# A change to a kernel

A Trainium2 kernel in raw Bass. Each change is traced through the code before it is run; then its result is given, and at the end why.

## The inputs

From the reference program:

~~~python
D_MODEL = 1024
BATCH = 1
SEQ = 512
DEPTH = 2
HEAD_DIM = 64
DIFF_W = (D_MODEL * 3 // 8)
DELTA_W = (D_MODEL * 3 // 8)
CONV_CH = D_MODEL - DIFF_W - DELTA_W
DIFF_HEADS = DIFF_W // HEAD_DIM
DIFF_DIM = HEAD_DIM // 2
DELTA_HEADS = DELTA_W // HEAD_DIM
CONV_WIDTH = 31
SHORT_CONV = 3
CHUNK = 64
Q_BLOCK = 128
D_FF = 4 * D_MODEL
IN_W = 2 * CONV_CH + 3 * DIFF_W + 4 * DELTA_W + 4 * DELTA_HEADS
NORM_EPS = 1e-6
N_EVEN = (DEPTH + 1) // 2
N_ODD = DEPTH // 2
MIX_WIDTH = 1024
A_GROUPS = 4
A_GROUP_DIM = 128
A_WIDTH = A_GROUPS * A_GROUP_DIM
CHUNK_2 = 128
SGU_LN_EPS = 1e-5
B_HEADS = 8
B_HEAD_DIM = 64
B_WIDTH = B_HEADS * B_HEAD_DIM
DECAY_LORA = 64
ICLR_LORA = 64
GATE_LORA = 128
B_IN = 3 * B_WIDTH + DECAY_LORA + ICLR_LORA + GATE_LORA
RWKV_GN_EPS = 64e-5
IN0 = 2 * A_WIDTH + B_IN
C_HEADS = 8
C_KV_HEADS = 2
C_GROUP = C_HEADS // C_KV_HEADS
C_HEAD_DIM = 64
C_WIDTH = C_HEADS * C_HEAD_DIM
KV_WIDTH = C_KV_HEADS * C_HEAD_DIM
N_BRANCH = 3
CMP_LEN = 32
SLC_BLK = 64
def setup_inputs(seed=0):
    out = dict(first_inputs(seed))
    for name, value in second_inputs(seed + 1).items():
        if name != "x":
            out[name + "_2"] = value
    return out
def setup_inputs(seed=0):
    import zlib
    import numpy as np
    out = dict(_drawn_inputs(seed))
    spreads = {}
    factors = {'conv_ln_b': 3.538,
     'sgu_ln_b_2': 8.0,
     'rwkv_w2_2': 6.028,
     'rwkv_gn_b_2': 7.045,
     'nsa_cmp_pos_k_2': 8.0,
     'nsa_cmp_pos_v_2': 5.627,
     'nsa_cmp_k_w1_2': 3.498,
     'nsa_cmp_k_w2_2': 3.495,
     'moe_router_b_2': 4.997}
    for name, (base, spread) in spreads.items():
        noise = np.random.default_rng([zlib.crc32(name.encode()), seed]).standard_normal(out[name].shape)
        drawn = base * np.exp(spread * noise) if base else spread * noise
        out[name] = jnp.asarray(drawn.astype(out[name].dtype))
    for name, factor in factors.items():
        out[name] = (out[name] * factor).astype(out[name].dtype)
    return out
~~~

## The kernel

This version passes the check below. Parts that the changes do not touch are left out, as marked.

~~~python
from contextlib import ExitStack, contextmanager
import math
import numpy as np
import concourse.bass as bass
from concourse import mybir
F32 = mybir.dt.float32
U32 = mybir.dt.uint32
I32 = mybir.dt.int32
F32R = mybir.dt.float32r
ACT = mybir.ActivationFunctionType
ALU = mybir.AluOpType
AX_X = mybir.AxisListType.X
P = 128
SEQ = 512
D_MODEL = 1024
KD = D_MODEL // P
TT = SEQ // P
DEPTH = 2
HEAD = 64
NORM_EPS = 1e-6
BIG = 1e30
DIFF_W = 384
DIFF_DIM = 32
DIFF_HEADS = DIFF_W // HEAD
DELTA_W = 384
DELTA_HEADS = DELTA_W // HEAD
CONV_CH = D_MODEL - DIFF_W - DELTA_W
CONV_T = CONV_CH // P
# ... lines 29 to 35 stand in the diff
U_CA, U_CG, U_DQ, U_DK, U_GQ, U_GK, U_GV, U_GZ = 0, 2, 4, 7, 10, 13, 16, 19
UT1 = 22
B_HEADS = 8
B_WIDTH = 512
A_WIDTH = 512
A_GROUPS = 4
RW_PAIRS = B_HEADS // 2
# ... lines 43 to 49 left out
C_HEADS = 8
C_KV = 2
# ... lines 52 to 70 left out
BLOCK_TILES = -(-BLOCK // P)
# ... lines 72 to 77 left out
class Columns:
    def __init__(self):
        self.at, self.size = {}, 0
    def add(self, name, n):
        self.at[name] = (self.size, n)
        self.size += n
        return self
    def __call__(self, tensor, name, i=None, n=1):
        first, size = self.at[name]
# ... lines 87 to 89 left out
CONST = Columns()
# ... lines 91 to 101 left out
VEC1 = Columns()
# ... lines 103 to 106 left out
VECE = Columns()
# ... lines 108 to 114 left out
class Steps:
    def __init__(self, engine, sem):
        self.engine, self.sem, self.count, self.open = engine, sem, {}, set()
    def did(self, instruction, sem=None):
        sem = self.sem if sem is None else sem
        self.count[sem] = self.count.get(sem, 0) + 1
        self.open.add(sem)
        return instruction.then_inc(sem, 1)
    def settle(self):
        for sem in [s for s in self.count if s in self.open]:
            self.engine.wait_ge(sem, self.count[sem])
        self.open = set()
@contextmanager
def phase(nc, *names):
    sems = [nc.alloc_semaphore(f"{n}_{nc.next_id()}") for n in names]
    with nc.Block() as block:
        yield (block, *sems)
    nc.clear_and_free_semaphores(sems)
    nc.all_engine_barrier()
@contextmanager
def buffers(nc, **shapes):
    with ExitStack() as stack:
        yield [stack.enter_context(nc.sbuf_tensor(f"{n}_{nc.next_id()}", s, F32)) for n, s in shapes.items()]
class Weights:
    def __init__(self, of_unit, units, tiles, kt):
        self.of_unit, self.units, self.tiles, self.kt = of_unit, units, tiles, kt
        self.size = tiles * kt * P
# ... lines 142 to 147 left out
    def __init__(self, nc, mem, weights, sems):
        self.nc, self.mem, self.weights, self.loaded, self.high_ready = nc, mem, weights, sems[:SLOTS], sems[SLOTS]
# ... lines 150 to 172 left out
def rms_norm(nc, mem, source, gain, out, add_to=None, following=None, vectors=(), ahead=(),
             store=None):
    with buffers(nc, squares=[P, KD, SEQ], scale=[P, SEQ]) as (squares, scale), phase(
            nc, "vectors_loaded", "ahead_loaded", "act_squares", "dve_squares", "sum_ready", "root_ready", "made",
            "stored", "dve_steps", *Primer.SEMS) as (
            block, vectors_loaded, ahead_loaded, act_squares, dve_squares, sum_ready, root_ready, made, stored,
            dve_steps, *primer_sems):
# ... lines 180 to 196 left out
        def _(act):
            for k in range(1, KD, 2):
                nc.scalar.activation(squares[:, k, :], source[:, k, :], ACT.Square).then_inc(act_squares, 1)
            primer.high(act)
            act.wait_ge(sum_ready, 1)
            nc.scalar.activation(scale[:, :], total[:, :], ACT.Sqrt, bias=mem.eps[:, 0:1],
                                 scale=1.0 / D_MODEL).then_inc(root_ready, 1)
        @block.tensor
        def _(pe):
            for k in range(KD):
                pe.wait_ge(act_squares if k % 2 else dve_squares, k // 2 + 1)
                last = nc.tensor.matmul(total[:, :], CONST(mem.const, "ones"), squares[:, k, :],
                                        start=(k == 0), stop=(k == KD - 1))
            last.then_inc(sum_ready, 1)
# ... lines 211 to 232 left out
    with buffers(nc, squares=[P, KD, SEQ], x_squares=[P, KD, SEQ], scale=[P, SEQ], x_scale=[P, SEQ]) as (
            squares, x_squares, scale, x_scale), phase(
            nc, "act_squares", "dve_squares", "sum_ready", "root_ready", "normed", "added", "added_squares",
            "x_sum_ready", "x_root_ready", "dve_steps", *Primer.SEMS) as (
            block, act_squares, dve_squares, sum_ready, root_ready, normed, added, added_squares,
            x_sum_ready, x_root_ready, dve_steps, *primer_sems):
# ... lines 239 to 241 left out
        def _(sp):
            primer.load(sp)
# ... lines 244 to 279 left out
            def add(k):
                dve.wait_ge(normed, k + 1)
                steps.did(nc.vector.tensor_tensor(x[:, k, :], x[:, k, :], branch[:, k, :], ALU.add), added)
# ... lines 283 to 302 left out
def linear(nc, mem, w, parts, evacuate=None, on_vector=False, source=None, gate=None, result=None, primed=0,
           following=None):
    units, tiles, kt, size = w.units, w.tiles, w.kt, w.size
# ... lines 306 to 314 left out
    with ExitStack() as stack:
# ... lines 316 to 321 left out
        gate_ready, gated_high, gated_low = sems[:n_gates], sems[n_gates:2 * n_gates], sems[2 * n_gates:3 * n_gates]
        sems = sems[3 * n_gates:]
        product, taken = sems[:n_banks], sems[n_banks:2 * n_banks]
# ... lines 325 to 340 left out
        def after(engine, sem, i, count=1):
# ... lines 342 to 421 left out
        def _(dve):
# ... lines 423 to 449 left out
            for s in range(min(SLOTS, units)):
# ... lines 451 to 454 left out
                if source is not None and s == 0:
                    for k in range(kt):
                        dve.wait_ge(source_high, k + 1)
                        nc.vector.tensor_tensor(parts[1][:, k, :], source[:, k, :], parts[0][:, k, :],
                                                ALU.subtract).then_inc(source_low, 1)
            rounds(dve, take, rest_of_weights, rest_of_following)
    return SPLIT if split_following else LOADED
def project(nc, mem, w, source, evacuate, on_vector=False, primed=0):
    with parts_of(nc, w.kt) as parts:
        linear(nc, mem, w, parts, evacuate, on_vector, source=source, primed=primed)
def later_units(weights, first, part=slice(None)):
    return lambda u: weights(u + first)[:, part]
def tile_at(tensor, index):
    return tensor[:, bass.ds(index, 1), :].rearrange("p a n -> p (a n)")
# ... lines 469 to 476 left out
def token_major(nc, mem, w, cols, source, out, following):
    with phase(nc, "product", "taken", *Primer.SEMS) as (block, product, taken, *primer_sems):
        primer = Primer(nc, mem, following, primer_sems)
        @block.sync
        def _(sp):
            primer.load(sp)
        @block.tensor
        def _(pe):
            for t in range(TT):
                for k in range(KD):
                    last = nc.tensor.matmul(mem.bank[t][:, 0:cols], source[:, k, t * P:(t + 1) * P],
                                            w[:, k * cols:(k + 1) * cols], start=(k == 0), stop=(k == KD - 1))
                last.then_inc(product, 1)
        @block.vector
        def _(dve):
            primer.low(dve)
        @block.scalar
        def _(act):
            primer.high(act)
            for t in range(TT):
                act.wait_ge(product, t + 1)
                nc.scalar.activation(out[:, t, 0:cols], mem.bank[t][:, 0:cols], ACT.Copy).then_inc(taken, 1)
            act.wait_ge(taken, TT)
class FeedForward:
    def __init__(self, w_up, w_down, hidden_tiles, gate):
        self.gate, self.part = gate, hidden_tiles // 2
        units = self.part // (2 if gate == "relu" else 1)
        width = self.part * P
        self.up = [Weights(later_units(w_up, half * units), units, 2, KD) for half in range(2)]
        self.down = [Weights(later_units(w_down, 0, slice(half * width, (half + 1) * width)), KD, 1, self.part)
                     for half in range(2)]
def feed_forward(nc, mem, ff, first_out, on_vector):
    with parts_of(nc, KD) as parts, parts_of(nc, ff.part) as hidden:
        primed = SPLIT
        for half in range(2):
            primed = linear(nc, mem, ff.up[half], parts, source=None if half else mem.h, gate=ff.gate, result=hidden,
# ... lines 513 to 718 stand in the diff
    per = TT * 2
    with buffers(nc, squares=[P, CONV_T + heads_tiles, SEQ], root=[P, tiles, TT, 2], wide=[P, tiles, TT, P],
                 gate=[P, PAIRS1, SEQ], gain=[P, 2]) as (squares, root, wide, gate, gain), phase(
            nc, "mean_ready", "centred", "squared", "summed", "rooted", "widened", "gated", "spread", "conv_normed",
            "normed", "dve_steps", *Primer.SEMS) as (
# ... lines 724 to 726 left out
        sums, spread_banks = mem.bank[0], mem.bank[1:]
        mean = spread_banks[heads_tiles]
        @block.sync
        def _(sp):
            primer.load(sp)
        @block.scalar
        def _(act):
            for i in range(heads_tiles):
                nc.scalar.activation(squares[:, first + i, :], y[:, first + i, :], ACT.Square).then_inc(squared, 1)
# ... lines 736 to 742 left out
            for part, (at, eps, width) in enumerate([(slice(0, PAIRS1), 1, HEAD), (slice(PAIRS1, heads_tiles), 0, HEAD),
                                                     (slice(heads_tiles, tiles), 1, CONV_CH)]):
                nc.scalar.activation(root[:, at, :, :].rearrange("p i t h -> p (i t h)"),
                                     sums[:, at.start * per:at.stop * per], ACT.Sqrt,
                                     bias=mem.eps[:, eps:eps + 1], scale=1.0 / width).then_inc(rooted, 1)
            for c in range(CONV_T):
                act.wait_ge(conv_normed, c + 1)
                nc.scalar.activation(y[:, c, :], y[:, c, :], ACT.Silu, scale=VEC1(vec, "ln_w", c),
                                     bias=VEC1(vec, "ln_b", c))
        @block.tensor
        def _(pe):
# ... lines 754 to 763 left out
            pe.wait_ge(squared, heads_tiles + CONV_T)
            for t in range(TT):
                at = heads_tiles * per + 2 * t
# ... lines 767 to 770 left out
            pe.wait_ge(centred, CONV_T)
# ... lines 772 to 812 left out
GH = 2 * DELTA_HEADS
# ... lines 814 to 817 left out
    with buffers(nc, conv=[P, n_conv, SEQ], squares=[P, n_norm, SEQ], root=[P, n_norm, TT, 2],
                 wide=[P, n_norm, TT, P], beta=[P, TT, GH], pre=[P, TT, GH], soft=[P, TT, GH], g=[P, TT, GH],
                 rate=[P, GH],
                 run=[P, TT, GH], total=[P, TT, GH]) as (
            conv, squares, root, wide, beta, pre, soft, g, rate, run, total), phase(
            nc, "conv_done", "silued", "squared", "norms_summed", "rooted", "widened", "norms_spread", "normed",
# ... lines 824 to 834 left out
            def take_rows(first, last):
                for n in range(first, last):
                    act.wait_ge(row_ready, n + 1)
                    nc.scalar.activation(rows[:, n, :], row_banks[n % len(row_banks)][:, :], ACT.Copy) \
                        .then_inc(row_taken, 1)
# ... lines 840 to 971 left out
    with buffers(nc, v=[P, SEQ]) as (v,), phase(
            nc, "staged", "turned", "turned_taken", "product", "bounded", "exped", "dve_steps") as (
            block, staged, turned, turned_taken, product, bounded, exped, dve_steps):
# ... lines 975 to 1040 left out
    def __init__(self, nc, rows, hp, b):
        self.nc, self.rows, self.hp, self.b = nc, rows, hp, b
        self.lanes = [slice(0, HEAD), slice(HEAD, 2 * HEAD)]
        self.streams = [(d, par) for d in range(2) for par in range(2)]
# ... lines 1045 to 1061 left out
def invert(nc, mem, neg, turned, upper, late=None, beside=None):
# ... lines 1063 to 1067 left out
    with buffers(nc, joint=[P, count, SEQ]) as (joint,), phase(
            nc, *[f"{w}{n}" for n in range(count) for w in ("flipped", "joined", "grown", "added")],
            "late_product", "late_taken", "rows_exped") as (block, *sems):
        *sems, late_product, late_taken, rows_exped = sems
        flipped, joined, grown, added = sems[0::4], sems[1::4], sems[2::4], sems[3::4]
# ... lines 1073 to 1075 left out
            def _(act):
                beside.scalar(rows_exped)
            @block.gpsimd
            def _(pool):
                beside.gpsimd(pool, rows_exped)
# ... lines 1081 to 1113 left out
                    last = nc.tensor.matmul(mem.bank[2 * n][:, c], neg[:, n, c], CONST(mem.const, "ident"),
                                            start=True, stop=True)
# ... lines 1116 to 1133 left out
    first_tile = CONV_T + PAIRS1
    with buffers(nc, w=[P, 2, SEQ], state=[P, 2, HEAD], fresh=[P, 2, 2, P], o=[P, 2, SEQ]) as (
            w, state, fresh, o), phase(
            nc, "solved", "solved_taken", "passed0", "passed1", "fresh0", "fresh1",
            "out0", "out1", "grown0", "grown1", "state0", "state1", "out_taken0", "out_taken1",
            "dve_steps") as (
            block, solved, solved_taken, passed0, passed1, fresh0, fresh1,
# ... lines 1141 to 1144 left out
        lanes = [slice(0, HEAD), slice(HEAD, 2 * HEAD)]
# ... lines 1146 to 1248 left out
        self.turned = mem.h[:, 4:8, :]
# ... lines 1250 to 1253 left out
        rows = [more[:, i * 2 * SEQ:(i + 1) * 2 * SEQ] for i in range(4)]
# ... lines 1255 to 1257 left out
    with buffers(nc, cols=[P, KINDS, TT, GH], rows=[P, GH, SEQ]) as (cols, rows):
# ... lines 1259 to 1269 left out
    with buffers(nc, mix=[P, A_GROUPS, P], bias=[P, A_GROUPS, P], ln=[P, 2, A_WIDTH], stats=[P, n_stats, 6],
                 moments=[P, n_stats, 2], root=[P, n_stats], shift=[P, n_stats], wa2=[P, B_WIDTH], g2=[P, B_WIDTH]) as (
            mix, bias, ln, stats, moments, root, shift, wa2, g2), phase(
            nc, "loaded", "gelued", "u_ready", "spread", "rooted", "normed", "mixed", "low_rank_loaded", "shifted",
            "inner", "product", "taken", "dve_steps") as (
            block, loaded, gelued, u_ready, spread, rooted, normed, mixed, low_rank_loaded, shifted,
# ... lines 1276 to 1280 left out
        def _(sp):
            sp.dma_start(mix[:, :, :], a["sgu_w"]).then_inc(loaded, 16)
            sp.dma_start(bias[:, :, :], a["sgu_b"].partition_broadcast(P)).then_inc(loaded, 16)
            sp.dma_start(ln[:, :, :], a["sgu_ln"].partition_broadcast(P)).then_inc(loaded, 16)
            sp.dma_start(wa2[:, :], a["wa2"]).then_inc(low_rank_loaded, 16)
            sp.dma_start(g2[:, :], a["g2"]).then_inc(low_rank_loaded, 16)
# ... lines 1287 to 1373 left out
def token_shift(nc, steps, vec, u, change, tiles, signal=None):
    first, n = tiles[0], len(tiles)
    part = u[:, first:first + n, :]
# ... lines 1377 to 1395 left out
        self.turned = mem.h[:, 2:4, :]
class MaskedProducts:
    def __init__(self, nc, mem, b):
        self.nc, self.mem = nc, mem
        self.sets = [(b.alpha, b.beta, "neg_lower_strict", b.neg), (b.kappa, b.alpha, "upper_strict", b.key_past),
                     (b.kappa, b.rho, "upper_in", b.key_seen), (b.beta, b.rho, "upper_in", b.rate_seen)]
        self.masked_groups, self.banks = 2 * (len(self.sets) - 1), 4
        self.groups = self.masked_groups + 1
        assert self.banks + 2 <= self.groups <= LEVELS
        self.key_past, self.v_rows, self.past = b.key_past, b.v_rows, b.past
    def multiply_group(self, bank, i, par):
        left, right, _, _ = self.sets[i]
        lanes = slice(par * HEAD, (par + 1) * HEAD)
# ... lines 1409 to 1413 left out
        _, _, mask, to = self.sets[i]
# ... lines 1415 to 1435 left out
    with buffers(nc, r=[P, SEQ], k=[P, SEQ], kk=[P, SEQ], bk=[P, SEQ], run=[P, SEQ], about=[P, SEQ],
                 up=[P, SEQ], down=[P, SEQ], before=[P, SEQ], squares=[P, SEQ], scale=[P, SEQ]) as (
            r, k, kk, bk, run, about, up, down, before, squares, scale), phase(
            nc, "staged", "kk_ready", "squared", "summed", "rooted", "about_ready", "before_ready", "ups", "factor_ready",
            "bonus_ready", "bonus_summed", "ready", "turned", "rows_taken", "product", "dve_steps") as (
            block, staged, kk_ready, squared, summed, rooted, about_ready, before_ready, ups, factor_ready,
# ... lines 1442 to 1635 left out
        def _(sp):
            primer.load(sp)
# ... lines 1638 to 1656 left out
        def _(act):
            for i in range(RW_PAIRS):
                act.wait_ge(centred, i + 1)
                nc.scalar.activation(squares[:, i, :], y[:, first + i, :], ACT.Square).then_inc(squared, 1)
            act.wait_ge(summed, 1)
            nc.scalar.activation(root[:, :, :, :].rearrange("p i t h -> p (i t h)"), sums[:, 0:RW_PAIRS * per],
                                 ACT.Sqrt, bias=mem.eps[:, 2:3], scale=1.0 / HEAD).then_inc(rooted, 1)
# ... lines 1664 to 1900 left out
        def score_bank(n, branch):
            return mem.bank[2 * (n % 2) + branch]
# ... lines 1903 to 1910 left out
            def take_turned(n):
                h, t = units[n]
                width = (t + 1) * P
                act.wait_ge(transposed, n + 1)
                if n >= 2:
                    act.wait_ge(applied, n - 1)
                for branch in (SLC, WIN):
                    nc.scalar.activation(turned[:, n % 2, branch, 0:width], mem.bank[5 + branch][:, 0:width], ACT.Copy) \
                        .then_inc(taken, 1)
# ... lines 1920 to 2150 left out
        def _(sp):
            sp.dma_start(router[:, :], a["router"]).then_inc(loaded, 16)
            sp.dma_start(bias[:, :], a["router_b"].partition_broadcast(P)).then_inc(loaded, 16)
# ... lines 2154 to 2184 left out
        def _(act):
            for n in range(TT * halves):
                t, half = divmod(n, halves)
                act.wait_ge(turned, n + 1)
                nc.scalar.activation(tokens[:, t, half * SEQ:(half + 1) * SEQ], mem.bank[2 + n % turn_banks][:, :],
                                     ACT.Copy).then_inc(turned_taken, 1)
            act.wait_ge(ranked, 1)
            nc.scalar.activation(part[:, :, 1], part[:, :, 1], ACT.Exp).then_inc(exped, 1)
# ... lines 2193 to 2283 left out
def run_jobs(nc, mem, a, tokens, job_key, job_gate, job_expert, job_count):
# ... lines 2285 to 2290 left out
    with buffers(nc, glu_ring=[P, EXP_SLOTS, glu_size], down_ring=[P, EXP_SLOTS, EXP_T * P], picks=[P, TT, BLOCK],
# ... lines 2292 to 2397 left out
        def _(act):
# ... lines 2399 to 2402 left out
            def gated_rows(j, half):
                for s in range(BLOCK_TILES):
                    n = half * BLOCK_TILES + s
                    act.wait_ge(turned, j * turns + (BLOCK_TILES + n + 1))
                    nc.scalar.activation(rows_high[0:heights[s], s, halves[half]], high[n][0:heights[s], :], ACT.Copy,
                                         scale=slot_gate[0:heights[s], s:s + 1]).then_inc(high_rows, 1)
# ... lines 2409 to 2423 left out
        def _(dve):
# ... lines 2425 to 2432 left out
            def job(j):
# ... lines 2434 to 2444 left out
                for half in range(2):
                    for s in range(BLOCK_TILES):
                        n = half * BLOCK_TILES + s
                        dve.wait_ge(high_rows, j * (2 * BLOCK_TILES) + (n + 1))
                        nc.vector.scalar_tensor_tensor(
                            out=rows_low[0:heights[s], s, halves[half]], in0=high[n][0:heights[s], :],
                            scalar=slot_gate[0:heights[s], s:s + 1], in1=rows_high[0:heights[s], s, halves[half]],
                            op0=ALU.mult, op1=ALU.subtract).then_inc(turned_out, 1)
                for k in range(KD):
                    dve.wait_ge(spread, j * KD + (k + 1))
                    dve.wait_ge(added, j * KD + (k + 1))
                    nc.vector.tensor_tensor(mem.x[:, k, :], mem.x[:, k, :], low[k % EXP_SLOTS][:, :], ALU.add) \
                        .then_inc(added, 1)
            job_loop(dve, job)
class Memory:
    def __init__(self, nc, stack):
        def sb(name, shape):
            return stack.enter_context(nc.sbuf_tensor(name, shape, F32))
# ... lines 2463 to 2469 left out
def load(nc, *pairs):
    with phase(nc, "loaded") as (block, loaded):
        @block.sync
        def _(sp):
            for to, source in pairs:
                sp.dma_start(to, source).then_inc(loaded, 16)
            sp.wait_ge(loaded, 16 * len(pairs))
# ... lines 2477 to 2486 left out
def first_block(nc, mem, a):
    with nc.Fori(0, DEPTH) as l, buffers(nc, vec=[P, VEC1.size]) as (vec,):
        with buffers(nc, y=[P, KD, SEQ], u=[P, UT1, SEQ], tm=[P, TT, TM1],
                     lam=[P, 4 * DIFF_DIM + 2], gates=[P, 2, 2 * DELTA_HEADS]) as (y, u, tm, lam, gates):
            with split_ring(nc, mem):
                w_in = Weights(unit_of(a["w_in1"], l), UT1 // 2, 2, KD)
                with buffers(nc, w_tm=[P, KD * TM1]) as (w_tm,):
                    rms_norm(nc, mem, mem.x, lambda k: VEC1(vec, "pre_mix", k), mem.h,
                             vectors=[(vec[:, :], layer_of(a["vec1"], l))],
                             ahead=[(w_tm[:, :], layer_of(a["w_tm1"], l)),
                                    (lam[:, :], a["lam"][bass.ds(l, 1), :].partition_broadcast(P)),
# ... lines 2498 to 2506 stand in the diff
                mixer_norms(nc, mem, vec, lam, u, y, w_out)
                project(nc, mem, w_out, y, copy_out(nc, mem.h), primed=SPLIT)
        ff = FeedForward(unit_of(a["w_ff1"], l), unit_of(a["w_ff2"], l), D_FF // P, "relu")
        with split_ring(nc, mem):
            add_norm(nc, mem, mem.h, lambda k: VEC1(vec, "post_mix", k), mem.x, lambda k: VEC1(vec, "pre_mlp", k), mem.h,
                     following=ff.up[0])
            feed_forward(nc, mem, ff, lambda half: add_out(nc, mem.h) if half else copy_out(nc, mem.h), bool)
        rms_norm(nc, mem, mem.h, lambda k: VEC1(vec, "post_mlp", k), None, add_to=mem.x)
# ... lines 2515 to 2538 left out
def constants():
# ... lines 2540 to 2568 left out
    put("not_first", np.arange(SEQ)[None, :] % P != 0)
    put("eps", np.array([NORM_EPS, 1e-5, RWKV_GN_EPS, 0.0]))
    m = np.zeros((P, CONSTM.size), np.float32)
    CONSTM(m, "experts")[...] = np.arange(N_EXPERTS)
    CONSTM(m, "experts_upto")[...] = np.tril(np.ones((N_EXPERTS, N_EXPERTS))).reshape(-1)
    CONSTM(m, "jobs")[...] = np.arange(MAX_JOBS + 1)
    CONSTM(m, "job_slots")[...] = BLOCK * np.arange(MAX_JOBS + 1)
    CONSTM(m, "slots")[...] = np.arange(BLOCK)
    levels = np.zeros((P, 2, LEVELS, P), np.float32)
    for n in range(LEVELS):
# ... lines 2579 to 2586 stand in the diff
    rope = np.zeros((P, 2, SEQ), np.float32)
    rope[:, 0, :] = 1
    for p in range(P):
        if d[p] < ROT_DIM:
            rope[p, 0], rope[p, 1] = np.cos(angle[:, d[p] % half]), np.sin(angle[:, d[p] % half])
    return {"const": c, "moe_const": m, "levels": levels, "dist": dist, "rope": rope}
def lay_out(i):
# ... lines 2594 to 2596 left out
    o_dv, o_g, o_b = 2 * CONV_CH + 2 * DIFF_W, 2 * CONV_CH + 3 * DIFF_W, 2 * CONV_CH + 3 * DIFF_W + 4 * DELTA_W
    fm = np.concatenate([w_in[:, :, :o_dv], w_in[:, :, o_g:o_b]], axis=2)
    tm = np.concatenate([w_in[:, :, o_dv:o_g], w_in[:, :, o_b:]], axis=2)
# ... lines 2600 to 2605 left out
    lam = np.zeros((DEPTH, 4 * DIFF_DIM + 2), np.float32)
# ... lines 2607 to 2638 left out
~~~

## The check

Each version is built for the chip and then run in the instruction-level simulator with its race detector on. The run must end, and the outputs must be finite and agree with the reference within bounds. A version can fail by a data race, a semaphore race, a deadlock, NaN or inf, wrong values, a read of memory that it has not written, or a refusal by the build. The simulator fills memory that was never written with NaN and refuses most reads of bytes that still belong to an earlier tile.

## Change 1, to the kernel above

~~~diff
--- before.py
+++ after.py
@@ -29,7 +29,7 @@
 CONV_WIDTH = 31
 SHORT_CONV = 3
 D_FF = 4 * D_MODEL
-assert (CONV_WIDTH - 1) % (DELTA_HEADS // 2) == 0 and DELTA_HEADS == DIFF_HEADS
+assert DELTA_HEADS == DIFF_HEADS
 PAIRS1 = DELTA_HEADS // 2
 GATES1 = 4 * DELTA_HEADS
 TM1 = DIFF_W + GATES1
@@ -513,206 +513,235 @@
                             primed=primed, following=ff.down[half])
             primed = linear(nc, mem, ff.down[half], hidden, first_out(half), on_vector=on_vector(half), primed=primed,
                             following=None if half else ff.up[1])
-def conv_gate(nc, mem, vec, u, padded, y, dist, distances):
+DIST_COLS = 2 * SEQ - P
+CONV_SLOTS = 4
+def diff_attention(nc, mem, vec, lam_rows, u, tm, y, distances):
+    first_tile = CONV_T
     half = CONV_WIDTH // 2
-    with buffers(nc, sig=[P, CONV_T, SEQ]) as (sig,), phase(nc, "gate_ready", "loaded", "dve_steps") as (
-            block, gate_ready, loaded, dve_steps):
+    wide = HEAD + 1
+    units = [(j, t, h) for j in range(PAIRS1) for t in range(TT) for h in range(2)]
+    n_units = len(units)
+    taps = [(i, c) for i in range(1, CONV_WIDTH) for c in range(CONV_T)]
+    with buffers(nc, padded=[P, CONV_T, SEQ + CONV_WIDTH - 1], sig=[P, CONV_T, SEQ], scaled=[P, CONV_SLOTS, SEQ],
+                 raw_dist=[P, DIST_COLS], prod=[P, 2, DIFF_DIM], dots=[P, 4], coef=[P, 1],
+                 values=[P, 2, TT, DIFF_HEADS, wide], probs=[P, 4, SEQ], turned=[P, 4, SEQ],
+                 tops=[P, 2 * n_units], inv=[P, n_units, 2], part=[P, 2, HEAD], rows=[P, 2, P]) as (
+            padded, sig, scaled, raw_dist, prod, dots, coef, values, probs, turned, tops, inv, part, rows), \
+            nc.sbuf_tensor(f"dist_{nc.next_id()}", [P, DIST_COLS], F32R) as dist, \
+            nc.sbuf_tensor(f"slopes_{nc.next_id()}", [P, DIFF_HEADS, P], F32R) as slopes, phase(
+            nc, "loaded", "q_scaled", "gate_ready", "dots_ready", "exps_ready", "coef_ready", "bias_ready",
+            "values_ready", "values_scaled", "padded_ready", "conv_begun", "scaled_ready", "added", "score", "topped",
+            "exped", "turn", "turned_ready", "applied", "inv_ready", "part_ready", "rows_done", "rows_turned",
+            "rows_taken", "dve_steps") as (
+            block, loaded, q_scaled, gate_ready, dots_ready, exps_ready, coef_ready, bias_ready,
+            values_ready, values_scaled, padded_ready, conv_begun, scaled_ready, added, score, topped,
+            exped, turn, turned_ready, applied, inv_ready, part_ready, rows_done, rows_turned,
+            rows_taken, dve_steps):
+        out_bank = mem.bank[7]
+        rows_at = slice(4 * wide, 4 * wide + P)
+        def score_bank(i):
+            return mem.bank[i % 4]
+        def turn_bank(i):
+            return mem.bank[4 + i % 3]
+        def product(n, m):
+            at = (2 * (n % 2) + m) * wide
+            return out_bank[:, at:at + wide]
         @block.sync
         def _(sp):
-            sp.dma_start(dist[:, :, :], distances).then_inc(loaded, 16)
-            sp.wait_ge(loaded, 16)
+            sp.dma_start(raw_dist[:, :], distances).then_inc(loaded, 16)
+        @block.gpsimd
+        def _(pool):
+            pool.wait_ge(conv_begun, CONV_T)
+            for n, (i, c) in enumerate(taps):
+                pool.wait_ge(scaled_ready, n + 1)
+                if n >= CONV_T:
+                    pool.wait_ge(added, n - CONV_T + 1)
+                nc.gpsimd.tensor_tensor(y[:, c, :], y[:, c, :], scaled[:, n % CONV_SLOTS, :], ALU.add).then_inc(added, 1)
         @block.scalar
         def _(act):
+            def scale_query(j):
+                nc.scalar.activation(u[:, U_DQ + j, :], u[:, U_DQ + j, :], ACT.Copy, scale=-DIFF_DIM ** -0.5) \
+                    .then_inc(q_scaled, 1)
+            def exponent(n):
+                for i in (2 * n, 2 * n + 1):
+                    act.wait_ge(topped, i + 1)
+                    if i >= 4:
+                        act.wait_ge(turn, i - 3)
+                    nc.scalar.activation(probs[:, i % 4, :], score_bank(i)[:, :], ACT.Exp, bias=tops[:, i:i + 1],
+                                         scale=-1.0).then_inc(exped, 1)
+            def first_part(n):
+                act.wait_ge(inv_ready, n + 1)
+                if n >= 2:
+                    act.wait_ge(rows_done, n - 1)
+                nc.scalar.activation(part[:, n % 2, :], product(n, 0)[:, 0:HEAD], ACT.Copy, scale=inv[:, n, 0:1]) \
+                    .then_inc(part_ready, 1)
+            def take_rows(g):
+                j, t, _ = units[2 * g]
+                act.wait_ge(rows_turned, g + 1)
+                nc.scalar.activation(y[:, first_tile + j, t * P:(t + 1) * P], out_bank[:, rows_at], ACT.Copy) \
+                    .then_inc(rows_taken, 1)
+            def scale_taps(first, last):
+                for n in range(first, last):
+                    i, c = taps[n]
+                    if n >= CONV_SLOTS:
+                        act.wait_ge(added, n - CONV_SLOTS + 1)
+                    nc.scalar.activation(scaled[:, n % CONV_SLOTS, :], padded[:, c, i:i + SEQ], ACT.Identity,
+                                         scale=VEC1(vec, "conv_w", c * CONV_WIDTH + i)).then_inc(scaled_ready, 1)
+            scale_query(0)
             for c in range(CONV_T):
                 nc.scalar.activation(sig[:, c, :], u[:, U_CG + c, :], ACT.Sigmoid).then_inc(gate_ready, 1)
+            act.wait_ge(dots_ready, 1)
+            nc.scalar.activation(dots[:, 2:4], dots[:, 0:2], ACT.Exp).then_inc(exps_ready, 1)
+            act.wait_ge(coef_ready, 1)
+            nc.scalar.activation(values[:, 1, :, :, 0:HEAD],
+                                 tm[:, :, 0:DIFF_W].rearrange("p t (h e) -> p t h e", h=DIFF_HEADS), ACT.Copy,
+                                 scale=coef[:, 0:1]).then_inc(values_scaled, 1)
+            for j in range(1, PAIRS1):
+                scale_query(j)
+            act.wait_ge(padded_ready, CONV_T)
+            for n in range(n_units):
+                exponent(n)
+                if n >= 2:
+                    first_part(n - 2)
+                if n >= 5 and n % 2:
+                    take_rows((n - 5) // 2)
+                scale_taps(n * len(taps) // n_units, (n + 1) * len(taps) // n_units)
+            for n in (n_units - 2, n_units - 1):
+                first_part(n)
+            for g in range((n_units - 4) // 2, n_units // 2):
+                take_rows(g)
+        @block.tensor
+        def _(pe):
+            def scored(n):
+                j, t, h = units[n]
+                if n >= 2:
+                    pe.wait_ge(exped, 2 * n - 2)
+                if (t, h) == (0, 0):
+                    pe.wait_ge(q_scaled, j + 1)
+                for m in range(2):
+                    lanes = slice(DIFF_DIM * (2 * h + m), DIFF_DIM * (2 * h + m + 1))
+                    nc.tensor.matmul(score_bank(2 * n + m)[:, :], u[lanes, U_DQ + j, t * P:(t + 1) * P],
+                                     u[lanes, U_DK + j, :], start=True, stop=False)
+                if n == 0:
+                    pe.wait_ge(bias_ready, 1)
+                first = SEQ - P - t * P
+                for m in range(2):
+                    nc.tensor.matmul(score_bank(2 * n + m)[:, :], slopes[:, 2 * j + h, :], dist[:, first:first + SEQ],
+                                     start=False, stop=True).then_inc(score, 1)
+            def transposed(n):
+                for i in (2 * n, 2 * n + 1):
+                    pe.wait_ge(exped, i + 1)
+                    if i >= 3:
+                        pe.wait_ge(turned_ready, i - 2)
+                    for b in range(TT):
+                        last = nc.tensor.transpose(turn_bank(i)[:, b * P:(b + 1) * P],
+                                                   probs[:, i % 4, b * P:(b + 1) * P], CONST(mem.const, "ident"))
+                    last.then_inc(turn, 1)
+            def apply(n):
+                j, t, h = units[n]
+                if n == 0:
+                    pe.wait_ge(values_ready, 2)
+                    pe.wait_ge(values_scaled, 1)
+                if n >= 2:
+                    pe.wait_ge(rows_done, n - 1)
+                for m in range(2):
+                    i = 2 * n + m
+                    pe.wait_ge(turned_ready, i + 1)
+                    for b in range(TT):
+                        last = nc.tensor.matmul(product(n, m), turned[:, i % 4, b * P:(b + 1) * P],
+                                                values[:, m, b, 2 * j + h, :], start=(b == 0), stop=(b == TT - 1))
+                last.then_inc(applied, 1)
+            def turn_rows(g):
+                pe.wait_ge(rows_done, 2 * g + 2)
+                if g >= 1:
+                    pe.wait_ge(rows_taken, g)
+                nc.tensor.transpose(out_bank[:, rows_at], rows[:, g % 2, :], CONST(mem.const, "ident")) \
+                    .then_inc(rows_turned, 1)
+            scored(0)
+            scored(1)
+            for n in range(n_units):
+                if n + 2 < n_units:
+                    scored(n + 2)
+                transposed(n)
+                if n >= 1:
+                    apply(n - 1)
+                if n >= 4 and n % 2 == 0:
+                    turn_rows((n - 4) // 2)
+            apply(n_units - 1)
+            for g in range((n_units - 4) // 2, n_units // 2):
+                turn_rows(g)
         @block.vector
         def _(dve):
             steps = Steps(dve, dve_steps)
+            def top(n):
+                for i in (2 * n, 2 * n + 1):
+                    dve.wait_ge(score, i + 1)
+                    nc.vector.tensor_reduce(tops[:, i:i + 1], score_bank(i)[:, :], AX_X, ALU.min).then_inc(topped, 1)
+            def take_turned(n):
+                if n >= 2:
+                    dve.wait_ge(applied, n - 1)
+                for i in (2 * n, 2 * n + 1):
+                    dve.wait_ge(turn, i + 1)
+                    nc.vector.tensor_copy(turned[:, i % 4, :], turn_bank(i)[:, :]).then_inc(turned_ready, 1)
+            def invert_sums(n):
+                dve.wait_ge(applied, n + 1)
+                at = 2 * (n % 2) * wide
+                sums = out_bank[:, at:at + 2 * wide].rearrange("p (m e) -> p m e", m=2)[:, :, HEAD]
+                nc.vector.reciprocal(inv[:, n, :], sums).then_inc(inv_ready, 1)
+            def second_part(n):
+                j, t, h = units[n]
+                dve.wait_ge(inv_ready, n + 1)
+                dve.wait_ge(part_ready, n + 1)
+                g = n // 2
+                if g >= 2:
+                    dve.wait_ge(rows_turned, g - 1)
+                nc.vector.scalar_tensor_tensor(
+                    out=rows[:, g % 2, h * HEAD:(h + 1) * HEAD], in0=product(n, 1)[:, 0:HEAD], scalar=inv[:, n, 1:2],
+                    in1=part[:, n % 2, :], op0=ALU.mult, op1=ALU.add).then_inc(rows_done, 1)
+            for m in range(2):
+                steps.did(nc.vector.tensor_tensor(prod[:, m, :], lam_rows[:, 2 * m * DIFF_DIM:(2 * m + 1) * DIFF_DIM],
+                                                  lam_rows[:, (2 * m + 1) * DIFF_DIM:(2 * m + 2) * DIFF_DIM], ALU.mult))
+            steps.settle()
+            steps.did(nc.vector.reduce_sum(dots[:, 0:2], prod[:, :, :], AX_X), dots_ready)
+            for h in range(DIFF_HEADS):
+                last = nc.vector.tensor_scalar(slopes[:, h, :], CONST(mem.const, "ident"),
+                                               CONST(mem.const, "slopes", h), None, ALU.mult)
+            steps.did(nc.vector.memset(values[:, :, :, :, HEAD:wide], 1.0), values_ready)
             steps.did(nc.vector.memset(padded[:, :, 0:half], 0.0))
             steps.did(nc.vector.memset(padded[:, :, half + SEQ:], 0.0))
+            dve.wait_ge(exps_ready, 1)
+            steps.did(nc.vector.tensor_tensor(coef[:, 0:1], dots[:, 3:4], dots[:, 2:3], ALU.subtract))
+            steps.settle()
+            steps.did(nc.vector.tensor_tensor(coef[:, 0:1], coef[:, 0:1], lam_rows[:, 4 * DIFF_DIM:4 * DIFF_DIM + 1],
+                                              ALU.subtract), coef_ready)
+            dve.wait_ge(loaded, 16)
+            nc.vector.tensor_copy(dist[:, :], raw_dist[:, :]).then_inc(bias_ready, 1)
+            steps.did(nc.vector.tensor_copy(values[:, 0, :, :, 0:HEAD],
+                                            tm[:, :, 0:DIFF_W].rearrange("p t (h e) -> p t h e", h=DIFF_HEADS)),
+                      values_ready)
             for c in range(CONV_T):
                 dve.wait_ge(gate_ready, c + 1)
                 steps.did(nc.vector.tensor_tensor(padded[:, c, half:half + SEQ], u[:, U_CA + c, :], sig[:, c, :],
-                                                  ALU.mult))
+                                                  ALU.mult), padded_ready)
             steps.settle()
             for c in range(CONV_T):
                 steps.did(nc.vector.tensor_scalar(y[:, c, :], padded[:, c, 0:SEQ],
                                                   VEC1(vec, "conv_w", c * CONV_WIDTH), VEC1(vec, "conv_b", c),
-                                                  ALU.mult, ALU.add))
-            steps.settle()
-CONV_PART = (CONV_WIDTH - 1) // PAIRS1
-CONV_STEPS = CONV_PART * CONV_T
-CONV_SLOTS = 4
-class ConvTaps:
-    def __init__(self, nc, vec, padded, y, window, taps, scaled, copied, scaled_ready, added):
-        self.nc, self.vec, self.padded, self.y = nc, vec, padded, y
-        self.window, self.taps, self.scaled = window, taps, scaled
-        self.copied, self.scaled_ready, self.added = copied, scaled_ready, added
-    def scale(self, act, first, last):
-        for n in range(first, last):
-            i, c = divmod(n, CONV_T)
-            act.wait_ge(self.copied, 1 + CONV_T)
-            if n >= CONV_SLOTS:
-                act.wait_ge(self.added, n - CONV_SLOTS + 1)
-            self.nc.scalar.activation(self.scaled[:, n % CONV_SLOTS, :], self.window[:, c, i:i + SEQ], ACT.Identity,
-                                      scale=self.taps[:, c, i:i + 1]).then_inc(self.scaled_ready, 1)
-    def add(self, pool, part):
-        first = VEC1.at["conv_w"][0] + 1
-        self.nc.gpsimd.tensor_copy(self.window[:, :, :],
-                                   self.padded[:, :, bass.ds(part * CONV_PART + 1, SEQ + CONV_PART - 1)]) \
-            .then_inc(self.copied, 1)
-        for c in range(CONV_T):
-            self.nc.gpsimd.tensor_copy(self.taps[:, c, :],
-                                       self.vec[:, bass.ds(part * CONV_PART + (first + c * CONV_WIDTH), CONV_PART)]) \
-                .then_inc(self.copied, 1)
-        for n in range(CONV_STEPS):
-            c = n % CONV_T
-            pool.wait_ge(self.scaled_ready, n + 1)
-            if n >= CONV_T:
-                pool.wait_ge(self.added, n - CONV_T + 1)
-            self.nc.gpsimd.tensor_tensor(self.y[:, c, :], self.y[:, c, :], self.scaled[:, n % CONV_SLOTS, :],
-                                         ALU.add).then_inc(self.added, 1)
-def diff_lambda(nc, mem, lam_rows, coef):
-    with buffers(nc, prod=[P, 2, DIFF_DIM], dots=[P, 4]) as (prod, dots), phase(
-            nc, "dots_ready", "exps_ready", "dve_steps") as (block, dots_ready, exps_ready, dve_steps):
-        @block.vector
-        def _(dve):
-            steps = Steps(dve, dve_steps)
-            for m in range(2):
-                steps.did(nc.vector.tensor_tensor(prod[:, m, :], lam_rows[:, 2 * m * DIFF_DIM:(2 * m + 1) * DIFF_DIM],
-                                                  lam_rows[:, (2 * m + 1) * DIFF_DIM:(2 * m + 2) * DIFF_DIM], ALU.mult))
-            steps.settle()
-            steps.did(nc.vector.reduce_sum(dots[:, 0:2], prod[:, :, :], AX_X), dots_ready)
-            steps.did(nc.vector.memset(coef[:, 0:1], 1.0))
-            dve.wait_ge(exps_ready, 1)
-            steps.did(nc.vector.tensor_tensor(dots[:, 0:1], dots[:, 3:4], dots[:, 2:3], ALU.subtract))
-            steps.settle()
-            steps.did(nc.vector.tensor_tensor(coef[:, 1:2], dots[:, 0:1], lam_rows[:, 4 * DIFF_DIM:4 * DIFF_DIM + 1],
-                                              ALU.subtract))
-            steps.settle()
-        @block.scalar
-        def _(act):
-            act.wait_ge(dots_ready, 1)
-            nc.scalar.activation(dots[:, 2:4], dots[:, 0:2], ACT.Exp).then_inc(exps_ready, 1)
-def diff_attention(nc, mem, vec, lam_rows, dist, u, tm, y, padded):
-    first_tile = CONV_T
-    units = [(h, t) for h in range(2) for t in range(TT)]
-    with buffers(nc, coef=[P, 2]) as (coef,):
-        diff_lambda(nc, mem, lam_rows, coef)
-        with nc.Fori(0, PAIRS1) as j, buffers(
-                nc, q=[P, SEQ], k=[P, SEQ], v=[P, TT, P], slope=[P, 2], scores=[P, 4, SEQ], tops=[P, 16],
-                sums=[P, 16], inv=[P, 16], mixed=[P, 2, SEQ], turned=[P, 2, SEQ], window=[P, CONV_T, SEQ + CONV_PART - 1],
-                taps=[P, CONV_T, CONV_PART], scaled=[P, CONV_SLOTS, SEQ]) as (
-                q, k, v, slope, scores, tops, sums, inv, mixed, turned, window, taps, scaled), phase(
-                nc, "staged", "dve_staged", "score", "topped", "exped", "mixed_ready", "turn", "turned_ready", "applied",
-                "conv_copied", "conv_scaled", "conv_added", "dve_steps") as (
-                block, staged, dve_staged, score, topped, exped, mixed_ready, turn, turned_ready, applied,
-                conv_copied, conv_scaled, conv_added, dve_steps):
-            out_bank = mem.bank[6]
-            convolution = ConvTaps(nc, vec, padded, y, window, taps, scaled, conv_copied, conv_scaled, conv_added)
-            @block.gpsimd
-            def _(pool):
-                convolution.add(pool, j)
-            @block.scalar
-            def _(act):
-                nc.scalar.activation(q[:, :], tile_at(u, j + U_DQ), ACT.Copy, scale=DIFF_DIM ** -0.5).then_inc(staged, 1)
-                nc.scalar.activation(k[:, :], tile_at(u, j + U_DK), ACT.Copy).then_inc(staged, 1)
-                def turned_copy(n):
-                    act.wait_ge(turn, n + 1)
-                    if n >= 2:
-                        act.wait_ge(applied, n - 1)
-                    nc.scalar.activation(turned[:, n % 2, :], mem.bank[4 + n % 2][:, :], ACT.Copy) \
-                        .then_inc(turned_ready, 1)
-                for n in range(len(units)):
-                    for m in range(2):
-                        i = 2 * n + m
-                        act.wait_ge(topped, n + 1)
-                        nc.scalar.activation(scores[:, i % 4, :], scores[:, i % 4, :], ACT.Exp, bias=tops[:, i:i + 1],
-                                             scale=-1.0, accum_out=sums[:, i:i + 1]).then_inc(exped, 1)
-                    if n >= 1:
-                        turned_copy(n - 1)
-                    convolution.scale(act, n * CONV_STEPS // len(units), (n + 1) * CONV_STEPS // len(units))
-                turned_copy(len(units) - 1)
-            @block.tensor
-            def _(pe):
-                pe.wait_ge(staged, 2)
-                pe.wait_ge(dve_staged, 1)
-                def scored(n):
-                    h, t = units[n]
-                    for m in range(2):
-                        i = 2 * n + m
-                        if i >= 4:
-                            pe.wait_ge(topped, (i - 4) // 2 + 1)
-                        lanes = slice(DIFF_DIM * (2 * h + m), DIFF_DIM * (2 * h + m + 1))
-                        nc.tensor.matmul(mem.bank[i % 4][:, :], q[lanes, t * P:(t + 1) * P], k[lanes, :],
-                                         start=True, stop=True).then_inc(score, 1)
-                def transposed(n):
-                    pe.wait_ge(mixed_ready, n + 1)
-                    if n >= 2:
-                        pe.wait_ge(turned_ready, n - 1)
-                    for b in range(TT):
-                        last = nc.tensor.transpose(mem.bank[4 + n % 2][:, b * P:(b + 1) * P],
-                                                   mixed[:, n % 2, b * P:(b + 1) * P], CONST(mem.const, "ident"))
-                    last.then_inc(turn, 1)
-                def apply(n):
-                    h, t = units[n]
-                    pe.wait_ge(turned_ready, n + 1)
-                    for b in range(TT):
-                        last = nc.tensor.matmul(out_bank[h * HEAD:(h + 1) * HEAD, t * P:(t + 1) * P],
-                                                v[:, b, h * HEAD:(h + 1) * HEAD], turned[:, n % 2, b * P:(b + 1) * P],
-                                                start=(b == 0), stop=(b == TT - 1))
-                    last.then_inc(applied, 1)
-                scored(0)
-                scored(1)
-                for n in range(len(units)):
-                    if n + 2 < len(units):
-                        scored(n + 2)
-                    transposed(n)
-                    if n >= 1:
-                        apply(n - 1)
-                apply(len(units) - 1)
-            @block.vector
-            def _(dve):
-                steps = Steps(dve, dve_steps)
-                steps.did(nc.vector.tensor_copy(v[:, :, :], tm[:, :, bass.ds(j * P, P)]), dve_staged)
-                steps.did(nc.vector.tensor_copy(slope[:, :], CONST(mem.const, "slopes")[:, bass.ds(j * 2, 2)]), dve_staged)
-                steps.settle()
-                def biased(n):
-                    h, t = units[n]
-                    for m in range(2):
-                        i = 2 * n + m
-                        dve.wait_ge(score, i + 1)
-                        if n >= 2:
-                            dve.wait_ge(mixed_ready, n - 1)
-                        steps.did(nc.vector.scalar_tensor_tensor(
-                            out=scores[:, i % 4, :], in0=dist[:, t, :], scalar=slope[:, h:h + 1],
-                            in1=mem.bank[i % 4][:, :], op0=ALU.mult, op1=ALU.subtract))
-                    steps.settle()
-                    i = 2 * n
-                    steps.did(nc.vector.tensor_reduce(tops[:, i:i + 2], scores[:, i % 4:i % 4 + 2, :], AX_X, ALU.min),
-                              topped)
-                def mix(n):
-                    i = 2 * n
-                    dve.wait_ge(exped, i + 2)
-                    steps.did(nc.vector.reciprocal(inv[:, i:i + 2], sums[:, i:i + 2]))
-                    steps.settle()
-                    steps.did(nc.vector.tensor_tensor(inv[:, i + 1:i + 2], inv[:, i + 1:i + 2], coef[:, 1:2], ALU.mult))
-                    if n >= 2:
-                        dve.wait_ge(turn, n - 1)
-                    steps.did(nc.vector.tensor_scalar(mixed[:, n % 2, :], scores[:, i % 4, :], inv[:, i:i + 1], None,
-                                                      ALU.mult))
-                    steps.settle()
-                    steps.did(nc.vector.scalar_tensor_tensor(
-                        out=mixed[:, n % 2, :], in0=scores[:, (i + 1) % 4, :], scalar=inv[:, i + 1:i + 2],
-                        in1=mixed[:, n % 2, :], op0=ALU.mult, op1=ALU.add), mixed_ready)
-                for n in range(len(units)):
-                    biased(n)
-                    if n >= 1:
-                        mix(n - 1)
-                mix(len(units) - 1)
-                dve.wait_ge(applied, len(units))
-                steps.did(nc.vector.tensor_copy(tile_at(y, j + first_tile), out_bank[:, :]))
-                steps.settle()
+                                                  ALU.mult, ALU.add), conv_begun)
+            for n in range(n_units):
+                top(n)
+                if n >= 3:
+                    second_part(n - 3)
+                if n >= 1:
+                    take_turned(n - 1)
+                if n >= 2:
+                    invert_sums(n - 2)
+            second_part(n_units - 3)
+            take_turned(n_units - 1)
+            invert_sums(n_units - 2)
+            second_part(n_units - 2)
+            invert_sums(n_units - 1)
+            second_part(n_units - 1)
 def mixer_norms(nc, mem, vec, lam_rows, u, y, following):
     first, heads_tiles = CONV_T, 2 * PAIRS1
     tiles = heads_tiles + 1
@@ -2498,9 +2527,7 @@
                                     (gates[:, :, :], a["gates"][bass.ds(l, 1), :, :].partition_broadcast(P))])
                     token_major(nc, mem, w_tm, TM1, mem.h, tm, w_in)
                 project(nc, mem, w_in, mem.h, copy_out(nc, u), primed=SPLIT)
-            with buffers(nc, padded=[P, CONV_T, SEQ + CONV_WIDTH - 1], dist=[P, TT, SEQ]) as (padded, dist):
-                conv_gate(nc, mem, vec, u, padded, y, dist, a["dist"])
-                diff_attention(nc, mem, vec, lam, dist, u, tm, y, padded)
+            diff_attention(nc, mem, vec, lam, u, tm, y, a["dist"])
             delta_net(nc, mem, vec, gates, u, tm, y)
             with split_ring(nc, mem):
                 w_out = Weights(unit_of(a["w_out1"], l), KD // 2, 2, KD)
@@ -2579,8 +2606,7 @@
         b = 2 ** n
         low = (i // (2 * b) == j // (2 * b)) & (i // b % 2 == 1) & (j // b % 2 == 0)
         levels[:, 0, n, :], levels[:, 1, n, :] = low.T, low
-    q = (np.arange(TT)[None, :, None] * P + np.arange(P)[:, None, None])
-    dist = np.abs(q - np.arange(SEQ)[None, None, :]).astype(np.float32)
+    dist = np.abs(np.arange(P)[:, None] + (SEQ - P) - np.arange(DIST_COLS)[None, :]).astype(np.float32)
     pos = np.arange(SEQ, dtype=np.float32)
     freq = (np.float32(ROPE_THETA) ** (-np.arange(0, ROT_DIM, 2, dtype=np.float32) / np.float32(ROT_DIM))).astype(np.float32)
     angle = pos[:, None] * freq[None, :]
~~~

### Trace

1. The hunks, in order.
 - The assert drops the `CONV_WIDTH` divisibility term.
 - `conv_gate`, `ConvTaps`, `diff_lambda` and the `Fori` over pairs go. One unrolled phase over 24 units `(j, t, h)` replaces them, with 25 semaphores. Banks 0-3 hold scores, 4-6 transposes, and 7 both the products and the turned rows.
 - `first_block` calls `diff_attention` once with `a["dist"]`.
 - `constants` makes `dist` [128, 896].

2. Is the bias right? `dist[p,c] = |p + 384 - c|`. The slice starts at `first = SEQ - P - t*P`: 384 at t=0, 0 at t=3. Column s gives |p + tP - s|. The largest end is 384+512 = 896 = `DIST_COLS`, so it is in bounds. `slopes[:, h, :]` is ident times the head's slope, and lhsT.T @ rhs therefore gives slope·dist. Head index 2j+h matches the old `bass.ds(j * 2, 2)`. The integers in `dist` are small, and both F32R tiles are written by Vector with F32R outputs. The query carries `-DIFF_DIM ** -0.5`, so the bank holds slope·dist - qk, the old quantity. Min, then Exp with scale -1 and bias min, stays at or below 1. Signs agree.

3. Are the slopes complete when PE reads them? Their writes carry no increment. `bias_ready` sits on the later Vector copy of `dist`. Two `steps.settle()` calls and the waits on `exps_ready` and `loaded` lie between or around them, and Vector is a strict FIFO, with completion of the later copy as the signal. `if n == 0: pe.wait_ge(bias_ready, 1)` precedes the first use.

4. Score banks. `scored(n)` waits `exped >= 2n-2`. n=2: exped 2, units' first pair 0,1 read, banks 0,1 free. n=12: exped 22, i up to 21 = unit 10. n=23: exped 44, unit 21. Each exponent follows its own `topped`, so the Vector read is also finished. The two open groups (m=0, m=1) are in different banks, so neither start clears the other's written-bits.

5. `probs` and turn banks. Exponent i waits `turn >= i-3`, meaning index i-4 has been transposed: i=4 needs turn 1, i=47 needs 44. `transposed` waits `turned_ready >= i-2`, so index i-3, the former user of bank 4+i%3, is copied. `turned[:, i%4]` is overwritten after `applied >= n-1`, which is unit n-2, holding i-4. All three distances match the slot counts.

6. Output arithmetic. lhsT is the [key, query] block and rhs is `values[:, m, b, 2j+h, :]` with 65 columns, giving [query, 65]. Column 64 is the sum, because the memset puts 1.0 in both m. `coef` scales only columns 0:64 of m=1 and equals exp(d0)... with the printed order, `dots[3]-dots[2]-lam`, the same expression as the old `coef[:,1:2]`. `second_part` adds product1·inv1 to part0·inv0, the old mix by linearity. The transpose of `rows` yields [h*64+e, query], placed in `y[:, first_tile+j, t*P:...]`.

7. Product slots. `product(n,m)` uses column (2(n%2)+m)·65, ending at 260; `rows_at` is 260:388, under 512. `apply(n)` waits `rows_done >= n-1`, i.e. `second_part(n-2)`, which itself follows `inv_ready` and `part_ready` of that unit. So all three readers are finished at n=2, 12 and 23. `part[n%2]` waits the same count. `rows[g%2]` waits `rows_turned >= g-1`; `turn_rows(g)` waits `rows_taken >= g`. The bytes are ordered.

8. Does bank 7 stay safe as a bank? On Vector, `take_turned(n-1)` releases `apply(n-1)`, and `invert_sums(n-2)` follows at once, reading other columns of bank 7. Nothing orders those two. The Trainium skill's PSUM page says that on silicon two engines in one bank and quadrant at once collide even at disjoint columns. The bytes are disjoint, and no line closes the bank question; it remains the main risk. Written-bits do not suffer: each four-matmul group and the transpose run to their end on PE before the next start in bank 7.

9. Deadlock, middle trip n=10. PE `scored(12)` needs exped 22, which is Scalar's `exponent(10)`; that needs topped 22 and turn 18, transposed(8). PE `apply(9)` needs `turned_ready` 20 (Vector `take_turned(9)`, trip 10) and rows_done 8 (`second_part(7)`, earlier in trip 10, needing `first_part(7)` of Scalar trip 9). `turn_rows(3)` needs rows_done 8 and rows_taken 3, from Scalar's `take_rows(2)` at trip 9. Scalar trip 10 `first_part(8)` needs inv_ready 9, Vector's `invert_sums(8)` at trip 10, which needs applied 9, from PE trip 9. No cycle.
 First trips: `apply(0)` in PE trip 1 waits `values_ready` 2 and `values_scaled` 1, both before the loops.
 Tail: Scalar runs take_rows(0..9) in the loop (n=5..23), then g=10 and 11; PE turns 0..9 in the loop (n=4..22), then 10, 11. The counts agree. Vector's tail does second_part(21), take_turned(23), invert(22), second(22), invert(23), second(23), complete.

10. Start-up. Scalar waits `dots_ready`, then `coef_ready`; Vector produces dots, waits `exps_ready`, settles, and produces coef. The in-place coef read follows `settle()`. Scalar waits `padded_ready` = 2 (`CONV_T`), and the border memsets are earlier and settled.

11. Convolution. `taps` is 30·2 = 60 pairs. Pool waits `conv_begun` 2, then `added >= n-1` for its read of `y`, which covers tap n-2 in the same channel. `scaled` slot reuse waits `added >= n-3`, tap n-4. Scale counts n*60//24 end at 60. Pool never depends on attention, so Scalar cannot be held forever. Each semaphore has one incrementing engine. The old code likewise left its last `added` increments unwaited, and the new phase ends through the same barrier.

12. Operands. `values[:, :, :, :, HEAD:wide]` has free dims 2, 4, 6, 1; the outer ones merge (strides 1560, 390, 65), so it fits if the builder folds them. The reciprocal is [P,2] on both sides. `second_part` has one PSUM input. Lanes start at 0/32/64/96.

13. Space. The new buffers are about 57.9 KB per partition against roughly 48 KB before. With u 45056, y 16384, tm 6528 and x, h 16384 each, this gives near 159 KB plus constants; the whole total cannot be formed.

14. Weighing: no byte race, count error or cycle follows from the printed lines. The riskiest access is PE writing bank 7 beside Vector and Scalar reads; `pe.wait_ge(rows_done, n - 1)` closes it for the bytes but not for the bank. If the race detector judges by bank, this is the first failure; next is a refusal over the memset's dims. The forecast leans to a pass.

Verdict before the run: it passes the check (chance of passing: 60 in 100).

### Result

The version failed with a data race.

~~~text
PsumBankConflict: PSUM bank conflict (core 0): DVE READ(bank7) and the earlier PE WRITE(bank7) both use PSUM bank 7, partitions 0-31, and nothing orders them: the earlier instruction is PE instruction #623 and engine DVE is only synchronized with PE instructions through #608.
Prior Instruction I-1487 :  PE Matmult out=[dt.float32@bank7_set+130:[[512, 128], [1, 65]]] in=[dt.float32@values_831_set+845:[[3120, 128], [1, 65]], dt.float32@turned_833_set+1280:[[2048, 128], [1, 128]]] start_tensor_calc=False stop_tensor_calc=False tile_size=(128, 128) tile_position=(0, 0) 
Current Instruction I-2174 : DVE Reciprocal wait:S[applied_858]>=1 out=[dt.float32@inv_835_set:[[48, 128], [1, 2]]] in=[dt.float32@bank7_set+64:[[512, 128], [65, 2]]]  update:S[inv_ready_859]++1
~~~

## Trying a fix

Step 8 found it: PE #623, I-1487, is a matmul of `apply(1)` at bank7+130, and I-2174 is `invert_sums(0)` reading bank7+64; `applied` >= 1 covers PE only through #608. Alternate units and the turned rows need bank-level separation or waits.

~~~diff
--- before.py
+++ after.py
@@ -538,13 +538,13 @@
             exped, turn, turned_ready, applied, inv_ready, part_ready, rows_done, rows_turned,
             rows_taken, dve_steps):
-        out_bank = mem.bank[7]
+        out_banks = mem.bank[6:8]
         rows_at = slice(4 * wide, 4 * wide + P)
         def score_bank(i):
             return mem.bank[i % 4]
         def turn_bank(i):
-            return mem.bank[4 + i % 3]
+            return mem.bank[4 + i % 2]
         def product(n, m):
             at = (2 * (n % 2) + m) * wide
-            return out_bank[:, at:at + wide]
+            return out_banks[n % 2][:, at:at + wide]
         @block.sync
         def _(sp):
@@ -579,5 +579,5 @@
                 j, t, _ = units[2 * g]
                 act.wait_ge(rows_turned, g + 1)
-                nc.scalar.activation(y[:, first_tile + j, t * P:(t + 1) * P], out_bank[:, rows_at], ACT.Copy) \
+                nc.scalar.activation(y[:, first_tile + j, t * P:(t + 1) * P], out_banks[0][:, rows_at], ACT.Copy) \
                     .then_inc(rows_taken, 1)
             def scale_taps(first, last):
@@ -632,6 +632,6 @@
                 for i in (2 * n, 2 * n + 1):
                     pe.wait_ge(exped, i + 1)
-                    if i >= 3:
-                        pe.wait_ge(turned_ready, i - 2)
+                    if i >= 2:
+                        pe.wait_ge(turned_ready, i - 1)
                     for b in range(TT):
                         last = nc.tensor.transpose(turn_bank(i)[:, b * P:(b + 1) * P],
@@ -645,4 +645,6 @@
                 if n >= 2:
                     pe.wait_ge(rows_done, n - 1)
+                if n >= 4 and n % 2 == 0:
+                    pe.wait_ge(rows_taken, n // 2 - 1)
                 for m in range(2):
                     i = 2 * n + m
@@ -653,8 +655,8 @@
                 last.then_inc(applied, 1)
             def turn_rows(g):
-                pe.wait_ge(rows_done, 2 * g + 2)
+                pe.wait_ge(rows_done, min(2 * g + 3, n_units))
                 if g >= 1:
                     pe.wait_ge(rows_taken, g)
-                nc.tensor.transpose(out_bank[:, rows_at], rows[:, g % 2, :], CONST(mem.const, "ident")) \
+                nc.tensor.transpose(out_banks[0][:, rows_at], rows[:, g % 2, :], CONST(mem.const, "ident")) \
                     .then_inc(rows_turned, 1)
             scored(0)
@@ -687,5 +689,5 @@
                 dve.wait_ge(applied, n + 1)
                 at = 2 * (n % 2) * wide
-                sums = out_bank[:, at:at + 2 * wide].rearrange("p (m e) -> p m e", m=2)[:, :, HEAD]
+                sums = out_banks[n % 2][:, at:at + 2 * wide].rearrange("p (m e) -> p m e", m=2)[:, :, HEAD]
                 nc.vector.reciprocal(inv[:, n, :], sums).then_inc(inv_ready, 1)
             def second_part(n):
~~~

Even units use bank 6 and odd units bank 7, so `rows_done` closes each reuse. Rows share bank 6: the transpose follows `second_part(2g+2)`, and `apply(2g+4)` follows `take_rows(g)`. Turns keep banks 4 and 5, hence `i - 1`. First, middle and tail trips, with the cap at 24, show no cycle. No SBUF is added. The remaining risk is a hidden fault, such as F32R rounding of the bias or a later phase not seen by the stopped run. Chance of passing: 80 in 100.

The patched version passed the check.

The pass confirms that separating the units by bank removes the reported conflict and leaves no reported race, deadlock or wrong value; the patched version was not run on a chip. It cures the fault. By the code, the waits on the shared rows bank are needed too: without them the row transpose could run beside the reads of unit 2g+2, and `apply(2g+4)` beside `take_rows(g)`, in bank 6. It gives up the third transpose bank, and row turns wait for one more unit. No run tested the row waits or the `i - 1` wait alone.

## Why change 1 failed

The rule is in the message and in the Trainium skill's PSUM page: a TensorE write overlapping a VectorE read in one bank and quadrant raises `PSUM_COLLISION`, even at disjoint columns, and the reader mostly gets wrong data. The kernel would be exposed to this on silicon whenever the two overlap.

Before the change, Vector read `out_bank` once per pair, after `dve.wait_ge(applied, len(units))`, and the sums came from `accum_out` in SBUF.

The trace in hindsight. Step 8 found the very pair. Step 14 then made it conditional, "If the race detector judges by bank", and forecast a pass. The check's text names data races and does not say whether banks count, but the skill page cited in step 8 makes the pair an error at disjoint columns, so an unordered pair should have been forecast as a failure. Running n=1 by hand shows no `rows_done` wait at all, and n=2 waits only for 1, `second_part(0)`.

Step 7 is right about bytes, but its two-unit distance should have been compared with one bank holding both slots.

Step 11's "Pool never depends on attention" is false as written: Pool waits for `scaled_ready`, which Scalar raises between its attention steps. There is still no cycle, because Scalar waits only for additions whose scaled taps it has already issued. The counts in steps 4, 5, 9 and 11 and the sums in step 13 recount correctly.

To carry over. When double-buffered PSUM slots are packed into one bank, test the order of every cross-engine pair in that bank that shares a quadrant, not just of the pairs on the same slot. A guard that reaches back two units does not by itself order the neighbouring unit's reads.
